# A change to a kernel

A Trainium2 kernel in raw Bass. Each change is traced through the code before it is run; then its result is given, and at the end why.

## The inputs

From the reference program:

~~~python
D_MODEL = 1024
BATCH = 1
SEQ = 512
DEPTH = 2
N_META = 16
GRID_W = 64
EPS = 1e-6
MLA_HEADS = D_MODEL // 128
MLA_NOPE = 64
MLA_ROPE = 32
MLA_V = 64
MLA_Q_RANK = D_MODEL // 4
MLA_KV_RANK = D_MODEL // 8
ROPE_THETA = 10000.0
Q_BLOCK = 128
NAT_HEADS = D_MODEL // 128
NAT_DIM = 64
WIN_ROWS = 8
WIN_COLS = 16
HY_WIDTH = D_MODEL // 2
HY_ORDER = 2
HY_SHORT = 3
HY_BANDS = 16
HY_EMB = 1 + 2 * HY_BANDS
HY_FFN = 64
HY_DIRS = 2
HY_TARGET = 1e-2
HY_MIN_RATE = math.log(1.0 / HY_TARGET) / 1.5
HY_MAX_RATE = math.log(1.0 / HY_TARGET) / 0.3
CF_WIDTH = D_MODEL // 2
CF_KERNEL = 31
MOE_GROUPS = 4
MOE_EXPERTS = 8
MOE_TOPK = 2
MOE_HIDDEN = D_MODEL // 4
A_IN_SIZES = (MLA_Q_RANK, MLA_KV_RANK, MLA_ROPE, NAT_HEADS * NAT_DIM, NAT_HEADS * NAT_DIM, NAT_HEADS * NAT_DIM)
A_OUT_WIDTH = MLA_HEADS * MLA_V + NAT_HEADS * NAT_DIM
C_IN_WIDTH = (HY_ORDER + 1) * HY_WIDTH + 2 * CF_WIDTH
C_OUT_WIDTH = HY_WIDTH + CF_WIDTH
~~~

The reference program's inputs, by name, type and shape:

~~~text
x: float32 [1, 512, 1024]
meta_tokens: float32 [16, 1024]
norm_mix: float32 [2, 1024]
norm_ffn: float32 [2, 1024]
norm_final: float32 [1024]
a_w_in: float32 [1, 1024, 1952]
mla_q_norm: float32 [1, 256]
mla_w_uq: float32 [1, 256, 768]
mla_kv_norm: float32 [1, 128]
mla_w_ukv: float32 [1, 128, 1024]
nat_rpb: float32 [1, 8, 15, 31]
a_w_out: float32 [1, 1024, 1024]
c_w_in: float32 [1, 1024, 2560]
hy_short_w: float32 [1, 3, 1536]
hy_short_b: float32 [1, 1536]
hy_ffn_w1: float32 [1, 33, 64]
hy_ffn_b1: float32 [1, 64]
hy_ffn_w2: float32 [1, 64, 64]
hy_ffn_b2: float32 [1, 64]
hy_ffn_w3: float32 [1, 64, 2048]
hy_sin_freq: float32 [1, 64]
hy_log_decay: float32 [1, 2, 2, 512]
hy_bias: float32 [1, 2, 512]
cf_dw_w: float32 [1, 31, 512]
cf_dw_b: float32 [1, 512]
cf_ln_g: float32 [1, 512]
cf_ln_b: float32 [1, 512]
c_w_out: float32 [1, 1024, 1024]
moe_w_group: float32 [2, 1024, 4]
moe_b_group: float32 [2, 4]
moe_w_router: float32 [2, 4, 1024, 8]
moe_b_router: float32 [2, 4, 8]
moe_w1: float32 [2, 4, 8, 1024, 256]
moe_w3: float32 [2, 4, 8, 1024, 256]
moe_w2: float32 [2, 4, 8, 256, 1024]
~~~

## The kernel

This version passes the check below. Parts that the changes do not touch are left out, as marked.

~~~python
import math
from contextlib import ExitStack
import numpy as np
import concourse.bass as bass
from concourse import mybir
F32 = mybir.dt.float32
I32 = mybir.dt.int32
ALU = mybir.AluOpType
ACT = mybir.ActivationFunctionType
AX = mybir.AxisListType
P = 128
D = 1024
KC = D // P
META = 16
SEQ = 512
T = META + SEQ
HT = T // 2
NT = 5
EPS = 1e-6
HEADS = 8
NOPE, ROPE, VD = 64, 32, 64
QK = NOPE + ROPE
QR, KVR = 256, 128
# ... lines 24 to 30 stand in the diff
HYC = HYW // P
CFK = 31
PAD31 = CFK // 2
HY_EMB, HY_FFN = 33, 64
NFFT = 2 * T
NF = T + 1
FC = 5
# ... lines 38 to 43 left out
def time_cols(t):
    return slice(META + P * t, META + P * t + P) if t < 4 else slice(0, META)
def tile_cols(t):
    return slice(P * t, P * t + rows_of(t))
class Chain:
    def __init__(self, sem):
        self.sem, self.n = sem, 0
    def link(self, eng, ins):
        self.n += 1
        ins.then_inc(self.sem, 1)
        eng.wait_ge(self.sem, self.n)
def build(nc, A):
    top = ExitStack()
    def sem(name):
        return top.enter_context(nc.semaphore(name))
    reused = {}
    def sem_again(name):
        if name not in reused:
            reused[name] = sem(name)
        return reused[name]
    def clear(*sems):
        for s in sems:
            nc.gpsimd.sem_clear(s)
    def scope_alloc(scope):
        def alloc(name, shape, dt=F32):
            return scope.enter_context(nc.sbuf_tensor(name, shape, dt))
        return alloc
    with top:
        sb = scope_alloc(top)
        ps = top.enter_context(nc.psum_tensor("ps", [P, 8, 512], F32))
        flat = ps[:, :, :].rearrange("p a b -> p (a b)")
        def pair(s, rows=slice(0, P)):
            return ps[rows, 2 * s:2 * s + 2, 0:HT]
        def halves(ap):
            return ap.rearrange("p (a b) -> p a b", a=2)
        h = sb("h", [P, NT, D])
        ident = sb("ident", [P, P])
        ones = sb("ones", [P, P])
# ... lines 82 to 110 stand in the diff
            s_tp, s_ea, s_ed = sem_again("norm_turned"), sem_again("norm_act_copied"), sem_again("norm_dve_copied")
            with ExitStack() as scope:
                al = scope_alloc(scope)
                gbc = al(f"{tag}_gbc", [P, D])
                ssq, ms, rt, rs = (al(f"{tag}_{n}", [P, NT]) for n in ("ssq", "ms", "rt", "rs"))
                with nc.Block() as block:
                    @block.sync
                    def _(sp):
                        sp.dma_start(gbc[:, :], gain).then_inc(s_gain, 16)
# ... lines 120 to 155 left out
                    def _(pe):
                        if yT is None:
                            return
                        for t in range(NT):
                            r = rows_of(t)
                            pe.wait_ge(s_xn, t + 1)
                            xc = xn[0:r, t, :].rearrange("p (q c) -> p c q", c=KC)
                            for half in range(2):
                                if t == 4:
                                    pe.wait_ge(s_ed if half else s_ea, 1)
                                bank = (2 * t + half) % 8
                                for c in range(4):
                                    last = pe.transpose(ps[:, bank, c * P:c * P + r], xc[:, 4 * half + c, :], ident[0:r, 0:r])
                                last.then_inc(s_tp, 1)
            clear(s_gain, s_set, s_sq, s_ms, s_rt, s_xn, s_tp, s_ea, s_ed)
# ... lines 171 to 183 stand in the diff
                        for k in range(KC):
                            last = pe.matmul(ps[0:rows_of(t), j % 8, :], chunk(k)[:, cols(t)], wo[:, k, n * 512:(n + 1) * 512],
                                             start=k == 0, stop=k == KC - 1)
# ... lines 187 to 220 stand in the diff
            lat, late, val = al(tag + "later", [P, P]), al(tag + "later_e", [NE, NE]), al(tag + "valid", [P, NT])
            f4, f8, erow, ecol, xrow = al(tag + "f4", [P, 4]), al(tag + "f8", [P, 8]), al(tag + "erow", [P, NE]), \
                al(tag + "ecol", [NE, 1]), al(tag + "xrow", [NE, NX])
# ... lines 224 to 233 left out
            s_ld, s_lg, s_ga, s_ex, s_M, s_cum, s_nt, s_base, s_ind, s_xe = sems(
# ... lines 235 to 239 left out
            with nc.Block() as block:
# ... lines 241 to 244 left out
                def _(sp):
                    for dst, name in loads:
                        sp.dma_start(dst, A[name]).then_inc(s_ld, 16)
# ... lines 248 to 270 left out
                def _(act):
                    act.wait_ge(s_ga, 1)
                    act.activation(g4[:, :, :], m4[:, :, :], ACT.Exp).then_inc(s_ex, 1)
                    act.wait_ge(s_ga, 2)
                    act.activation(col(EE), col(TMP), ACT.Exp).then_inc(s_ex, 1)
                @block.vector
                def _(dve):
# ... lines 278 to 336 left out
                    dve.tensor_scalar(ntb[:, :], ones[0:NE, :], nt[:, 0:1], None, ALU.mult).then_inc(s_nt, 1)
# ... lines 338 to 348 left out
                    for k, (rk, ex, b) in enumerate(((RK0, EX0, B0), (RK1, EX1, B1))):
                        tt(pr[:, :, :], OH[:, k, :, :], ps[:, 7, 0:NE].unsqueeze(1).to_broadcast([P, NT, NE]), ALU.mult)
                        reduce(col(b), pr[:, :, :], ALU.add)
                        ts(col(b), col(b), float(CAP), float((NE - 1) * CAP), ALU.mult, ALU.add)
                        ts(col(ex), col(ex), float(CAP), None, ALU.mult)
                        ts(col(LT), col(rk), float(CAP), None, ALU.is_lt)
                        tt(col(TMP), col(ex), col(b), ALU.subtract)
                        tt(col(TMP), col(TMP), col(LT), ALU.mult)
                        tt(col(TMP), col(TMP), col(b), ALU.add)
                        tt(col(TM2), col(TMP), col(rk), ALU.add)
                        do(dve.tensor_copy(posi[:, k, :], col(TM2)))
# ... lines 360 to 587 stand in the diff
                            dve.scalar_tensor_tensor(out=h[0:r, t, :], in0=yg[0:r, n, :], scalar=gate[0:r, k, t:t + 1],
# ... lines 589 to 598 stand in the diff
            Vn = al("Vn", [P, NT, HEADS * VD])
            with ExitStack() as scope:
                al = scope_alloc(scope)
                yT = al("yT_a", [P, KC, T])
                with ExitStack() as s2:
                    xn = scope_alloc(s2)("xn_a", [P, NT, D])
                    norm_phase("nrm0", A["norm_mix0"], xn, yT)
# ... lines 606 to 610 left out
                s_w = [sem(f"a1_w{j}_loaded") for j in range(R)]
                s_wnv, s_job, s_ea, s_ed = sem("a1_wnv_loaded"), sem("a1_product"), sem("a1_act_copied"), sem("a1_dve_copied")
                with ExitStack() as s2:
# ... lines 614 to 616 left out
                    with nc.Block() as block:
                        @block.sync
                        def _(sp):
                            for j in range(NJ):
                                if j >= R:
                                    sp.wait_ge(s_job, j - R + 1)
                                sp.dma_start(wr[:, j % R, :, :], A["wa"][j]).then_inc(s_w[j % R], 16)
                                if j == R - 1:
                                    sp.dma_start(wnv[:, :, :], A["wnv"]).then_inc(s_wnv, 16)
# ... lines 626 to 652 left out
                        def _(act):
                            for j in range(0, NJ + NT, 2):
                                copy_out(j, act, act.copy, s_ea)
                        @block.vector
                        def _(dve):
                            for j in range(1, NJ + NT, 2):
                                copy_out(j, dve, dve.tensor_copy, s_ed)
                with ExitStack() as s2:
# ... lines 661 to 677 left out
                    with nc.Block() as block:
                        @block.sync
                        def _(sp):
                            for dst, name in ((wuq[:, :, :], "wuq"), (wsw[:, :, :], "wsw"), (wkn[:, :], "wkn"), (wv[:, :], "wv"),
                                              (gl[:, :], "gl"), (rc[:, :], "rope_cos"), (rsn[:, :], "rope_sin")):
                                sp.dma_start(dst, A[name]).then_inc(s_ld, 16)
# ... lines 684 to 707 left out
                        def _(pool):
                            pool.wait_ge(s_kr, 1)
                            for g in range(HEADS):
                                pool.tensor_copy(kT[NOPE:QK, g, :], kr[NOPE:QK, :]).then_inc(s_kc, 1)
                            pool.wait_ge(s_kc, HEADS)
# ... lines 713 to 752 left out
                        def _(act):
                            act.wait_ge(s_ms, 2)
                            act.activation(sq[:, 0:2, :], mr[:, :, :], ACT.Sqrt).then_inc(s_rt, 1)
                            for g in range(HEADS):
                                act.wait_ge(s_q, g + 1)
                                act.copy(halves(qT[0:NOPE, g, :]), pair(2 * (g % 2), slice(0, NOPE))).then_inc(s_qa, 1)
                            for g in range(HEADS + NT):
                                act.wait_ge(s_k, g + 1)
                                if g < HEADS:
                                    act.copy(halves(kT[0:NOPE, g, :]), pair(g % 4, slice(0, NOPE))).then_inc(s_ka, 1)
# ... lines 763 to 770 stand in the diff
                al = scope_alloc(scope)
                Pb = al("Pb", [P, 2, NT, T])
                PT = al("PT", [P, 2, NT, T])
                tb = al("tb", [P, HEADS, 14, GRID_W])
                mk = al("mk", [P, GRID_W])
                mx, ng, sm, rc = (al(f"at_{n}", [P, 10]) for n in ("mx", "ng", "sm", "rc"))
                s_tb, s_bias, s_sc, s_ng, s_ex, s_rc, s_pn, s_tr, s_te, s_pv, s_me = (sem(f"at_{n}") for n in (
                    "table_loaded", "bias_ready", "scores", "max_ready", "exps", "reciprocal", "normed",
                    "turned", "turned_copied", "pv", "merged"))
                s_cl = sem("at_meta_cleared")
# ... lines 781 to 787 left out
                with nc.Block() as block:
                    @block.sync
                    def _(sp):
                        sp.dma_start(tb[:, :, :, :], A["nat_table"]).then_inc(s_tb, 16)
# ... lines 792 to 797 stand in the diff
                            if n < STEPS:
                                g, t = divmod(n, NT)
                                s, r = n % 2, rows_of(t)
                                if n >= 2:
                                    pe.wait_ge(s_ex, n - 1)
                                if g < HEADS:
                                    for k in range(2):
                                        last = pe.matmul(ps[0:r, 2 * s + k, 0:HT], qT[0:QK, g, time_cols(t)],
# ... lines 806 to 814 left out
                                last.then_inc(s_sc, 1)
# ... lines 816 to 841 left out
                    def _(dve):
# ... lines 843 to 847 left out
                        for n in range(STEPS + LAG):
                            if n < STEPS:
# ... lines 850 to 860 left out
                                else:
# ... lines 862 to 870 left out
                                    cols = T if t < 4 else META
# ... lines 872 to 890 left out
                    def _(act):
                        for n in range(STEPS + PVLAG + NT):
                            if n < STEPS:
# ... lines 894 to 898 left out
                                if g < HEADS:
                                    if t == 0 and g >= 2:
                                        act.wait_ge(s_tr, NT * (g - 1))
                                    act.activation(halves(prob(n)), pair(n % 2, slice(0, r)), ACT.Exp, bias=ng[0:r, b:b + 1],
                                                   scale=MLA_SCALE, accum_out=sm[0:r, b:b + 1]).then_inc(s_ex, 1)
                                else:
                                    row = prob(n)[:, 0:T if t < 4 else META]
                                    act.activation(row, row, ACT.Exp, bias=ng[0:r, b:b + 1],
                                                   accum_out=sm[0:r, b:b + 1]).then_inc(s_ex, 1)
                            m = n - LAG - NT
                            if m >= 0 and m % NT == 0 and m // NT < NH:
# ... lines 910 to 912 left out
                                act.copy(halves(mT[o:o + 64, g // 2, :]), pair(3, slice(o, o + 64))).then_inc(s_me, 1)
                    @block.gpsimd
                    def _(pool):
                        for n in range(STEPS):
                            g, t = divmod(n, NT)
                            b = n % 10
# ... lines 919 to 926 stand in the diff
            glu = al("glu", [P, HYC, T + 2 * PAD31])
            cc = al("cc", [P, HYC, T])
            with ExitStack() as scope:
                al = scope_alloc(scope)
                yT = al("yT_c", [P, KC, T])
                with ExitStack() as s2:
                    xn = scope_alloc(s2)("xn_c", [P, NT, D])
# ... lines 934 to 938 left out
                sg = al("c1_sigmoid", [P, 2, T])
                sw = al("short_w", [P, NHY, 3])
                sbias = al("short_b", [P, NHY])
                s_w = [sem(f"c1_w{j}_loaded") for j in range(R)]
                s_ld, s_pad, s_job, s_ea, s_ed, s_cv = (sem(f"c1_{n}") for n in (
                    "short_loaded", "pads_set", "product", "act_copied", "gated", "short_done"))
                with nc.Block() as block:
                    @block.sync
                    def _(sp):
                        sp.dma_start(sw[:, :, :], A["short_w"]).then_inc(s_ld, 16)
                        sp.dma_start(sbias[:, :], A["short_b"]).then_inc(s_ld, 16)
                        for j in range(NJ):
                            if j >= R:
                                sp.wait_ge(s_job, j - R + 1)
                            sp.dma_start(wr[:, j % R, :, :], A["wc"][j]).then_inc(s_w[j % R], 16)
# ... lines 954 to 1009 left out
            with ExitStack() as scope:
# ... lines 1011 to 1013 left out
                CD = al("CD", [P, 2 * FC, HYW])
# ... lines 1015 to 1020 left out
                w3 = al("w3f", [HY_FFN, 4, HYW])
                feat = al("feat", [HY_EMB, T])
                w1 = al("w1f", [HY_EMB, HY_FFN])
                w2 = al("w2f", [HY_FFN, HY_FFN])
# ... lines 1025 to 1034 left out
                s_tp, s_zt, s_sp, s_se, s_ab, s_cx, s_iv, s_z, s_dw = (sem(f"c2_{n}") for n in (
# ... lines 1036 to 1038 left out
                with nc.Block() as block:
# ... lines 1040 to 1044 left out
                    def _(sp):
                        for dst, name in small:
                            sp.dma_start(dst, A[name]).then_inc(s_ld, 16)
                        sp.dma_start(dft[:, :, :], A["dft"]).then_inc(s_ld2, 16)
                        sp.dma_start(idft[:, :, :], A["idft"]).then_inc(s_ld2, 16)
# ... lines 1050 to 1136 left out
                    def _(dve):
# ... lines 1138 to 1163 left out
                        for o in range(2):
# ... lines 1165 to 1181 left out
                            for m in range(FC):
                                bank = 2 * (m % 2)
# ... lines 1184 to 1189 left out
                                C, Dm = CD[:, m, :], CD[:, FC + m, :]
# ... lines 1191 to 1206 left out
            with ExitStack() as scope:
                al = scope_alloc(scope)
                wo = al("wo_c", [P, KC, D])
                s_wo = sem("c5_w_loaded")
                with ExitStack() as s2:
# ... lines 1212 to 1216 left out
                    with nc.Block() as block:
                        @block.sync
                        def _(sp):
                            sp.dma_start(lg[:, :, :], A["ln_gb"]).then_inc(s_ld, 16)
                            load_out_weights(sp, wo, A["c_w_out"], s_wo)
                        @block.tensor
                        def _(pe):
                            for n in range(2):
                                for c in range(HYC):
                                    last = pe.matmul(ps[:, n, 0:HT], ones[:, :], cc[:, c, n * HT:(n + 1) * HT], start=c == 0, stop=c == HYC - 1)
                            last.then_inc(s_s1, 1)
                            pe.wait_ge(s_sq, 1)
                            for n in range(2):
                                for c in range(HYC):
                                    last = pe.matmul(ps[:, 2 + n, 0:HT], ones[:, :], sq[:, c, n * HT:(n + 1) * HT], start=c == 0, stop=c == HYC - 1)
                            last.then_inc(s_s2, 1)
                        @block.vector
                        def _(dve):
# ... lines 1235 to 1238 left out
                            dve.tensor_tensor(sq[:, :, :], cc[:, :, :], cc[:, :, :], ALU.mult).then_inc(s_sq, 1)
# ... lines 1240 to 1243 left out
                            dve.tensor_tensor(cc[:, :, :], cc[:, :, :], bc, ALU.mult).then_inc(s_xc, 1)
                        @block.scalar
                        def _(act):
                            act.wait_ge(s_ms, 1)
                            act.activation(rt[:, :], mu[:, :], ACT.Sqrt).then_inc(s_rt, 1)
                            act.wait_ge(s_ld, 16)
                            act.wait_ge(s_xc, 1)
                            for c in range(HYC):
# ... lines 1252 to 1259 stand in the diff
            s_out = sem("output_stored")
            with nc.Block() as block:
                @block.sync
                def _(sp):
                    for t in range(4):
                        sp.dma_start(A["out"][0, P * t:P * t + P, :], xn[:, t, :]).then_inc(s_out, 16)
                    sp.wait_ge(s_out, 64)
# ... lines 1267 to 1272 stand in the diff
    c, s = np.cos(ang), np.sin(ang)
    t["rope_cos"] = np.tile(np.concatenate([c, c]), (4, 1))
    t["rope_sin"] = np.tile(np.concatenate([-s, s]), (4, 1))
# ... lines 1276 to 1310 left out
def lay_out(x):
    a = dict(tables())
    by_chunk = lambda w: w.reshape(P, KC, -1, P).transpose(2, 0, 1, 3)
    cols = lambda v: v.reshape(-1, P).T
# ... lines 1315 to 1334 left out
    half, qc = np.divmod(np.arange(P), GRID_W)
# ... lines 1336 to 1371 left out
~~~

## The check

Each version is built for the chip and then run in the instruction-level simulator with its race detector on. The run must end, and the outputs must be finite and agree with the reference within bounds. A version can fail by a data race, a semaphore race, a deadlock, NaN or inf, wrong values, a read of memory that it has not written, or a refusal by the build. The simulator fills memory that was never written with NaN and refuses most reads of bytes that still belong to an earlier tile. The race detector takes semaphore waits and drains, with what follows from them, as order. Queue order serves between TensorE's matmuls and transposes, except in the row-tile case below; on another engine it does not order a compute instruction's write after an earlier compute instruction's read, whatever the distance. It also counts as data races, when nothing orders them, two engines on one PSUM bank and 32-partition quadrant, reads included; two matmuls from different row tiles of one tiling mode into one bank and quadrant; and two Pool instructions in which different Q7 cores both read or both write the same 16 partitions, the cores being counted from each operand's start partition. A wait on an engine's compute instruction covers its earlier compute instructions. Most reads of SBUF or PSUM bytes last written under another tensor's name are refused, padding included.

## Change 1, to the kernel above

~~~diff
--- before.py
+++ after.py
@@ -24,7 +24,8 @@
 WIN_ROWS, WIN_COLS, GRID_W = 8, 16, 64
 GROUPS, EXPERTS, HID = 4, 8, 256
 NE = GROUPS * EXPERTS
-CAP = 96
+CAP = 64
+RING = 4
 NX = (2 * T - 1) // CAP
 SLOTS = (NE + NX) * CAP
 HYW = 512
@@ -82,29 +83,23 @@
         dve_chain, act_chain = Chain(sem("dve_chain")), Chain(sem("act_chain"))
         xs = nc.dram_tensor("xs_rows", [SLOTS, D], F32).ap()
         ys = nc.dram_tensor("ys_rows", [SLOTS, D], F32).ap()
-        s_in, s_one, s_zero, s_clear = sem("inputs_loaded"), sem("ones_set"), sem("zeros_set"), sem("slots_cleared")
-        with ExitStack() as scope:
-            zeros = scope_alloc(scope)("zeros", [CAP, D])
-            with nc.Block() as block:
-                @block.sync
-                def _(sp):
-                    sp.dma_start(h[:, 0:4, :], A["x"].rearrange("b (t p) d -> p (b t) d", p=P)).then_inc(s_in, 16)
-                    sp.dma_start(h[0:META, 4, :], A["meta_tokens"]).then_inc(s_in, 16)
-                    sp.dma_start(ident[:, :], A["ident"]).then_inc(s_in, 16)
-                    sp.wait_ge(s_in, 48)
-                @block.vector
-                def _(dve):
-                    dve.memset(zeros[:, :], 0.0).then_inc(s_zero, 1)
-                    dve.memset(ones[:, :], 1.0).then_inc(s_one, 1)
-                    dve.wait_ge(s_one, 1)
-                @block.scalar
-                def _(act):
-                    act.wait_ge(s_zero, 1)
-                    for n in range(SLOTS // CAP):
-                        act.dma_start(xs[n * CAP:(n + 1) * CAP, :], zeros[:, :]).then_inc(s_clear, 16)
-                    for n in range(NE, NE + NX):
-                        act.dma_start(ys[n * CAP:(n + 1) * CAP, :], zeros[:, :]).then_inc(s_clear, 16)
-                    act.wait_ge(s_clear, 16 * (NE + 2 * NX))
+        s_in, s_one, s_clear = sem("inputs_loaded"), sem("ones_set"), sem("slots_cleared")
+        with nc.Block() as block:
+            @block.sync
+            def _(sp):
+                sp.dma_start(h[:, 0:4, :], A["x"].rearrange("b (t p) d -> p (b t) d", p=P)).then_inc(s_in, 16)
+                sp.dma_start(h[0:META, 4, :], A["meta_tokens"]).then_inc(s_in, 16)
+                sp.dma_start(ident[:, :], A["ident"]).then_inc(s_in, 16)
+                sp.wait_ge(s_in, 48)
+            @block.vector
+            def _(dve):
+                dve.memset(ones[:, :], 1.0).then_inc(s_one, 1)
+                dve.wait_ge(s_one, 1)
+        def clear_slots(eng):
+            rows = [xs[n:n + P, :] for n in range(0, SLOTS, P)] + [ys[n:n + P, :] for n in range(NE * CAP, SLOTS, P)]
+            for r in rows:
+                eng.dma_start(r, A["zeros"]).then_inc(s_clear, 16)
+            eng.wait_ge(s_clear, 16 * len(rows))
         def norm_phase(tag, gain, xn, yT):
             s_gain, s_set, s_sq, s_ms, s_rt, s_xn = (sem_again(f"norm_{n}") for n in (
                 "gain_loaded", "ssq_set", "squares_summed", "mean_ready", "root_ready", "xn_ready"))
@@ -171,13 +166,16 @@
         def load_out_weights(sp, wo, w, s_wo):
             for k in range(KC):
                 sp.dma_start(wo[:, k, :], w[k * P:(k + 1) * P, :]).then_inc(s_wo, 16)
-        def out_phase(tag, chunk, wo, s_wo, cols):
+        def out_phase(tag, chunk, wo, s_wo, cols, tiles, prefetch):
             s_job, s_add = sem(f"{tag}_product"), sem(f"{tag}_added")
             with nc.Block() as block:
+                @block.sync
+                def _(sp):
+                    prefetch(sp)
                 @block.tensor
                 def _(pe):
                     pe.wait_ge(s_wo, 16 * KC)
-                    for j in range(2 * NT):
+                    for j in range(2 * tiles):
                         t, n = divmod(j, 2)
                         if j >= 8:
                             pe.wait_ge(s_add, j - 7)
@@ -187,34 +185,51 @@
                         last.then_inc(s_job, 1)
                 @block.vector
                 def _(dve):
-                    for j in range(2 * NT):
+                    for j in range(2 * tiles):
                         t, n = divmod(j, 2)
                         r = rows_of(t)
                         hh = h[0:r, t, n * 512:(n + 1) * 512]
                         dve.wait_ge(s_job, j + 1)
                         dve.tensor_tensor(hh, hh, ps[0:r, j % 8, :], ALU.add).then_inc(s_add, 1)
-                    dve.wait_ge(s_add, 2 * NT)
-        def moe_phase(L):
+                    dve.wait_ge(s_add, 2 * tiles)
+        def expert_weights(L, ring_scope):
             W = [A[n][L].rearrange("g e a b -> (g e) a b") for n in ("moe_w1", "moe_w3", "moe_w2")]
             W1, W3 = (w.rearrange("e (p c) f -> e p c f", c=KC) for w in W[0:2])
             W2 = W[2].rearrange("e (p c) n -> e p c n", c=2)
+            def ral(name, shape):
+                return ring_scope.enter_context(nc.sbuf_tensor(f"m{L}_{name}", shape, F32, side="right"))
+            w1, w3, w2 = ral("w1", [P, RING, KC, HID]), ral("w3", [P, RING, KC, HID]), ral("w2", [P, RING, 2, D])
+            s_w13 = [sem_again(f"moe_w13_{r}") for r in range(RING)]
+            s_w2 = [sem_again(f"moe_w2_{r}") for r in range(RING)]
+            def load_w13(sp, e, r, sm=None):
+                sp.dma_start(w1[:, r, :, :], W1[e]).then_inc(sm or s_w13[r], 16)
+                sp.dma_start(w3[:, r, :, :], W3[e]).then_inc(sm or s_w13[r], 16)
+            def load_w2(sp, e, r, sm=None):
+                sp.dma_start(w2[:, r, :, :], W2[e]).then_inc(sm or s_w2[r], 16)
+            def prefetch(sp):
+                for r in range(RING):
+                    load_w13(sp, r, r)
+                    load_w2(sp, r, r)
+            return w1, w3, w2, s_w13, s_w2, load_w13, load_w2, prefetch
+        def moe_phase(L, weights, ring_scope, tiles):
             tag = f"m{L}_"
             def sems(*names):
                 return [sem_again("moe_" + n) for n in names]
             with ExitStack() as moe:
                 al = scope_alloc(moe)
-                xn = al(tag + "xn", [P, NT, D])
                 gate = al(tag + "gate", [P, 2, NT])
                 posi = al(tag + "posi", [P, 2, NT], I32)
                 xe = al(tag + "extra", [1, NX + 1], I32)
                 with ExitStack() as scope:
                     al = scope_alloc(scope)
+                    xn = al(tag + "xn", [P, NT, D])
                     yT = al(tag + "yT", [P, KC, T])
                     norm_phase(f"nrm{2 * L + 1}", A[f"norm_ffn{L}"], xn, yT)
                     route_phase(L, tag, sems, al, yT, gate, posi, xe)
-                scatter_phase(tag, xn, posi)
-                expert_phase(tag, sems, W1, W3, W2, xe)
-                combine_phase(tag, sems, gate, posi)
+                    scatter_phase(tag, xn, posi, tiles)
+                expert_phase(tag, sems, weights, xe)
+                ring_scope.close()
+                combine_phase(tag, sems, gate, posi, tiles)
         def route_phase(L, tag, sems, al, yT, gate, posi, xe):
             NL = GROUPS + NE
             wr, br = al(tag + "wr", [P, KC, NL]), al(tag + "br", [P, NL])
@@ -360,228 +375,224 @@
                     dve.wait_ge(s_xe, 1)
                     do(dve.tensor_copy(xe[:, :], ps[0:1, 6, 0:NX + 1]))
             clear(s_ld, s_lg, s_ga, s_ex, s_M, s_cum, s_nt, s_base, s_ind, s_xe)
-        def scatter_phase(tag, xn, posi):
+        def scatter_phase(tag, xn, posi, tiles):
             s_sc = sem(tag + "rows_scattered")
             with nc.Block() as block:
                 @block.gpsimd
                 def _(pool):
-                    for t in range(NT):
+                    for t in range(tiles):
                         for k in range(2):
                             r = rows_of(t)
                             pool.indirect_dma_start(xs[:, :], bass.IndirectOffsetOnAxis(posi[0:r, k, t:t + 1], 0),
                                                     xn[0:r, t, :], None).then_inc(s_sc, 16)
-                    pool.wait_ge(s_sc, 2 * NT * 16)
-        def expert_phase(tag, sems, W1, W3, W2, xe):
+                    pool.wait_ge(s_sc, 2 * tiles * 16)
+        def expert_phase(tag, sems, weights, xe):
+            w1, w3, w2, s_w13, s_w2, load_w13, load_w2, _ = weights
             with ExitStack() as scope:
                 al = scope_alloc(scope)
-                w1, w3 = al(tag + "w1", [P, 2, KC, HID]), al(tag + "w3", [P, 2, KC, HID])
-                w2 = al(tag + "w2", [P, 2, 2, D])
-                xg = al(tag + "xg", [CAP, 2, D])
+                xg = al(tag + "xg", [CAP, RING, D])
                 xgT = al(tag + "xgT", [P, KC, CAP])
-                sg, hd = al(tag + "sg", [CAP, HID]), al(tag + "hd", [CAP, HID])
+                sg, hd = al(tag + "sg", [P, HID]), al(tag + "hd", [CAP, HID])
                 hT = al(tag + "hT", [P, 2, CAP])
-                yb = al(tag + "yb", [CAP, 2, D])
-                s_w13 = list(sems("w13_0", "w13_1"))
-                s_w2 = list(sems("w2_0", "w2_1"))
-                s_x = list(sems("x_0", "x_1"))
-                s_yo = list(sems("y_out_0", "y_out_1"))
-                s_tx, s_txc, s_ab, s_sg, s_hd, s_th, s_thc, s_y, s_ya, s_yd = sems(
+                yb = al(tag + "yb", [P, 2, D // 2])
+                s_x = sems(*(f"x_{r}" for r in range(RING)))
+                s_yo = sems("y_out_0", "y_out_1")
+                s_tx, s_txc, s_ab, s_sg, s_hd, s_th, s_thc, s_y, s_yd = sems(
                     "x_turned", "xT_copied", "hidden_products", "silu_done", "hidden_ready", "hidden_turned", "hT_copied",
-                    "y_product", "y_act_copied", "y_dve_copied")
+                    "y_product", "y_copied")
                 s_ew, s_ex, s_eo = sems("extra_weights", "extra_x", "extra_y_out")
-                C = slice(0, CAP)
-                def turn_x(pe, u):
-                    xc = xg[:, u, :].rearrange("p (q c) -> p c q", c=KC)
+                C, UP = slice(0, CAP), slice(CAP, 2 * CAP)
+                Q = NE // RING
+                def turn_x(pe, r, sm=None, value=None):
+                    if value is not None:
+                        value = value if isinstance(value, int) else pe.snap(value)
+                    pe.wait_ge(s_x[r], 16)
+                    if value is not None:
+                        pe.wait_ge(sm or s_x[r], value)
+                    xc = xg[:, r, :].rearrange("p (q c) -> p c q", c=KC)
                     for c in range(KC):
-                        last = pe.transpose(ps[:, c // 4, (c % 4) * CAP:(c % 4 + 1) * CAP], xc[:, c, :], ident[C, C])
+                        last = pe.transpose(ps[:, 0, c * CAP:(c + 1) * CAP], xc[:, c, :], ident[C, C])
                     last.then_inc(s_tx, 1)
-                def hidden(pe, w, bank, u):
+                def hidden(pe, r, bank):
                     for c in range(KC):
-                        last = pe.matmul(ps[C, bank, 0:HID], xgT[:, c, :], w[:, u, c, :], start=c == 0, stop=c == KC - 1)
-                    return last
-                def turn_hidden(pe):
+                        pe.matmul(ps[C, bank, 0:HID], xgT[:, c, :], w1[:, r, c, :], start=c == 0, stop=c == KC - 1)
+                        last = pe.matmul(ps[UP, bank, 0:HID], xgT[:, c, :], w3[:, r, c, :], start=c == 0, stop=c == KC - 1)
+                    last.then_inc(s_ab, 1)
+                def turn_hidden(pe, value):
+                    value = value if isinstance(value, int) else pe.snap(value)
+                    pe.wait_ge(s_hd, 1)
+                    pe.wait_ge(s_hd, value)
                     hc = hd[:, :].rearrange("p (q c) -> p c q", c=2)
                     for c in range(2):
-                        last = pe.transpose(ps[:, 4, c * CAP:(c + 1) * CAP], hc[:, c, :], ident[C, C])
+                        last = pe.transpose(ps[:, 1, c * CAP:(c + 1) * CAP], hc[:, c, :], ident[C, C])
                     last.then_inc(s_th, 1)
-                def output(pe, u):
-                    for n in range(2):
-                        for c in range(2):
-                            last = pe.matmul(ps[C, 5 + n, :], hT[:, c, :], w2[:, u, c, n * 512:(n + 1) * 512], start=c == 0, stop=c == 1)
+                def output(pe, r):
+                    for c in range(2):
+                        pe.matmul(ps[C, 5, :], hT[:, c, :], w2[:, r, c, 0:512], start=c == 0, stop=c == 1)
+                        last = pe.matmul(ps[UP, 5, :], hT[:, c, :], w2[:, r, c, 512:D], start=c == 0, stop=c == 1)
                     last.then_inc(s_y, 1)
-                def pe_step(pe, e, q, u, first=False, last=False):
+                def pe_step(pe, e, q, r, last=False):
                     pe.wait_ge(s_txc, e + 1)
-                    pe.wait_ge(s_w13[u], 32 * (q + 1))
-                    if not first:
-                        pe.wait_ge(s_hd, e)
-                    hidden(pe, w1, 2, u)
-                    if not first:
-                        turn_hidden(pe)
-                    hidden(pe, w3, 3, u).then_inc(s_ab, 1)
+                    pe.wait_ge(s_w13[r], 32 * (q + 1))
+                    hidden(pe, r, 2 + r % 2)
+                    turn_hidden(pe, e)
                     if not last:
-                        pe.wait_ge(s_x[1 - u], 16 * (q + 1 + u))
-                        turn_x(pe, 1 - u)
-                    if not first:
-                        pe_output(pe, e, q - 1 + u, 1 - u)
-                def pe_output(pe, e, q, u):
+                        n = (r + 1) % RING
+                        turn_x(pe, n, value=16 * (q + (2 if n == 0 else 1)))
+                    pe_output(pe, e, q if r else q - 1, (r - 1) % RING)
+                def pe_output(pe, e, q, r):
                     pe.wait_ge(s_thc, e)
-                    pe.wait_ge(s_w2[u], 16 * (q + 1))
-                    pe.wait_ge(s_ya, e)
+                    pe.wait_ge(s_w2[r], 16 * (q + 1))
                     pe.wait_ge(s_yd, e)
-                    output(pe, u)
+                    output(pe, r)
                 def copy_xT(act, e):
                     act.wait_ge(s_tx, e + 1)
-                    act.copy(xgT[:, :, :].rearrange("p (a c) n -> p a (c n)", a=2), ps[:, 0:2, 0:4 * CAP]).then_inc(s_txc, 1)
-                def silu(act, e):
+                    act.copy(xgT[:, :, :].rearrange("p c n -> p (c n)"), ps[:, 0, :]).then_inc(s_txc, 1)
+                def silu(act, e, bank):
                     act.wait_ge(s_ab, e + 1)
-                    act.activation(sg[:, :], ps[C, 2, 0:HID], ACT.Silu).then_inc(s_sg, 1)
-                def hide(dve, e):
+                    act.activation(sg[UP, :], ps[C, bank, 0:HID], ACT.Silu).then_inc(s_sg, 1)
+                def store_y(act, e, u, sm):
+                    act.wait_ge(s_yd, e + 2)
+                    for n, part in enumerate((C, UP)):
+                        act.dma_start(slot_rows(ys, e)[:, n * 512:(n + 1) * 512], yb[part, u, :]).then_inc(sm, 16)
+                def hide(dve, e, bank):
                     dve.wait_ge(s_sg, e + 1)
-                    dve.tensor_tensor(hd[:, :], sg[:, :], ps[C, 3, 0:HID], ALU.mult).then_inc(s_hd, 1)
+                    dve.tensor_tensor(hd[:, :], sg[UP, :], ps[UP, bank, 0:HID], ALU.mult).then_inc(s_hd, 1)
                 def copy_hT(dve, e):
                     dve.wait_ge(s_th, e + 1)
-                    dve.tensor_copy(hT[:, :, :].rearrange("p a b -> p (a b)"), ps[:, 4, 0:2 * CAP]).then_inc(s_thc, 1)
-                def load_w13(sp, e, u, sm):
-                    sp.dma_start(w1[:, u, :, :], W1[e]).then_inc(sm, 16)
-                    sp.dma_start(w3[:, u, :, :], W3[e]).then_inc(sm, 16)
-                def load_w2(sp, e, u, sm):
-                    sp.dma_start(w2[:, u, :, :], W2[e]).then_inc(sm, 16)
+                    dve.tensor_copy(hT[:, :, :].rearrange("p a b -> p (a b)"), ps[:, 1, 0:2 * CAP]).then_inc(s_thc, 1)
+                def copy_y(dve, e, u):
+                    dve.wait_ge(s_y, e + 1)
+                    dve.tensor_copy(yb[:, u, :], ps[:, 5, :]).then_inc(s_yd, 1)
                 def slot_rows(buf, e):
                     return buf[bass.ds(e * CAP, CAP), :]
                 with nc.Block() as block:
                     @block.sync
                     def _(sp):
-                        def load_x(e, u, sm):
-                            sp.dma_start(xg[:, u, :], slot_rows(xs, e)).then_inc(sm, 16)
-                        for e in range(2):
-                            load_x(e, e, s_x[e])
-                            load_w13(sp, e, e, s_w13[e])
-                            load_w2(sp, e, e, s_w2[e])
-                        with sp.Fori(0, NE // 2 - 1) as i:
-                            for u in range(2):
-                                sp.wait_ge(s_tx, 2 * i + u + 1)
-                                load_x(2 * i + 2 + u, u, s_x[u])
-                                sp.wait_ge(s_ab, 2 * i + u + 1)
-                                load_w13(sp, 2 * i + 2 + u, u, s_w13[u])
-                                sp.wait_ge(s_y, 2 * i + u + 1)
-                                load_w2(sp, 2 * i + 2 + u, u, s_w2[u])
+                        def load_x(e, r, sm):
+                            sp.dma_start(xg[:, r, :], slot_rows(xs, e)).then_inc(sm, 16)
+                        for r in range(RING):
+                            load_x(r, r, s_x[r])
+                        with sp.Fori(0, Q - 1) as i:
+                            for r in range(RING):
+                                e = RING * i + RING + r
+                                sp.wait_ge(s_tx, RING * i + r + 1)
+                                load_x(e, r, s_x[r])
+                                sp.wait_ge(s_ab, RING * i + r + 1)
+                                load_w13(sp, e, r)
+                                sp.wait_ge(s_y, RING * i + r + 1)
+                                load_w2(sp, e, r)
                         n_extra = sp.value_load(xe[0:1, 0:1], min_val=0, max_val=NX)
                         with sp.If(n_extra > 0):
-                            with sp.Fori(0, n_extra) as j:
-                                sp.wait_ge(s_y, NE + j)
-                                load_x(NE + j, 0, s_ex)
-                                e = sp.value_load(xe[0:1, bass.ds(j + 1, 1)], min_val=0, max_val=NE - 1)
-                                load_w13(sp, e, 0, s_ew)
-                                load_w2(sp, e, 0, s_ew)
+                            sp.wait_ge(s_y, NE - RING + 1)
+                            e = sp.value_load(xe[0:1, 1:2], min_val=0, max_val=NE - 1)
+                            load_x(NE, 0, s_ex)
+                            load_w13(sp, e, 0, s_ew)
+                            load_w2(sp, e, 0, s_ew)
+                            with sp.If(n_extra > 1):
+                                with sp.Fori(1, n_extra) as j:
+                                    sp.wait_ge(s_y, NE + j)
+                                    e = sp.value_load(xe[0:1, bass.ds(j + 1, 1)], min_val=0, max_val=NE - 1)
+                                    load_x(NE + j, 0, s_ex)
+                                    load_w13(sp, e, 0, s_ew)
+                                    load_w2(sp, e, 0, s_ew)
+                            with sp.Else():
+                                sp.nop()
                     @block.tensor
                     def _(pe):
-                        pe.wait_ge(s_x[0], 16)
                         turn_x(pe, 0)
-                        pe_step(pe, 0, 0, 0, first=True)
-                        with pe.Fori(0, NE // 2 - 1) as i:
-                            pe_step(pe, 2 * i + 1, i, 1)
-                            pe_step(pe, 2 * i + 2, i + 1, 0)
-                        pe_step(pe, NE - 1, NE // 2 - 1, 1, last=True)
-                        pe.wait_ge(s_hd, NE)
-                        turn_hidden(pe)
-                        pe_output(pe, NE, NE // 2 - 1, 1)
+                        pe.wait_ge(s_txc, 1)
+                        pe.wait_ge(s_w13[0], 32)
+                        hidden(pe, 0, 2)
+                        turn_x(pe, 1)
+                        with pe.Fori(0, Q - 1) as i:
+                            for k in range(RING):
+                                r = (k + 1) % RING
+                                pe_step(pe, RING * i + k + 1, i + (k + 1) // RING, r)
+                        for e in range(NE - RING + 1, NE):
+                            pe_step(pe, e, Q - 1, e % RING, last=e == NE - 1)
+                        turn_hidden(pe, NE)
+                        pe_output(pe, NE, Q - 1, RING - 1)
                         n_extra = pe.value_load(xe[0:1, 0:1], min_val=0, max_val=NX)
                         with pe.If(n_extra > 0):
                             with pe.Fori(0, n_extra) as j:
+                                turn_x(pe, 0, s_ex, 16 * (j + 1))
+                                pe.wait_ge(s_txc, NE + j + 1)
                                 pe.wait_ge(s_ew, 48 * (j + 1))
-                                pe.wait_ge(s_ex, 16 * (j + 1))
-                                turn_x(pe, 0)
-                                pe.wait_ge(s_txc, NE + j + 1)
-                                hidden(pe, w1, 2, 0)
-                                hidden(pe, w3, 3, 0).then_inc(s_ab, 1)
-                                pe.wait_ge(s_hd, NE + j + 1)
-                                turn_hidden(pe)
+                                hidden(pe, 0, 2)
+                                turn_hidden(pe, NE + j + 1)
                                 pe.wait_ge(s_thc, NE + j + 1)
-                                pe.wait_ge(s_ya, NE + j + 1)
                                 pe.wait_ge(s_yd, NE + j + 1)
                                 output(pe, 0)
-                    def copy_y(eng, copy, e, u, half, done):
-                        eng.wait_ge(s_y, e + 1)
-                        copy(yb[:, u, half * 512:(half + 1) * 512], ps[C, 5 + half, :]).then_inc(done, 1)
                     @block.scalar
                     def _(act):
-                        act.sem_inc(s_ya, 1)
-                        copy_xT(act, 0)
-                        def act_step(e, q, u, first=False, last=False):
-                            silu(act, e)
+                        def act_step(e, r, last=False):
+                            act.wait_ge(s_hd, e)
+                            silu(act, e, 2 + r % 2)
                             if not last:
                                 copy_xT(act, e + 1)
-                            if not first:
-                                copy_prev(e, q - 1 + u, 1 - u)
-                        def store_y(e, u, sm):
-                            act.wait_ge(s_ya, e + 2)
-                            act.wait_ge(s_yd, e + 2)
-                            act.dma_start(slot_rows(ys, e), yb[:, u, :]).then_inc(sm, 16)
-                        def copy_prev(e, q, u, waits=True):
-                            if waits:
-                                act.wait_ge(s_yo[u], 16 * q)
-                            copy_y(act, act.copy, e - 1, u, 0, s_ya)
-                            store_y(e - 1, u, s_yo[u])
-                        act_step(0, 0, 0, first=True)
-                        silu(act, 1); copy_xT(act, 2); copy_prev(1, 0, 0, False)
-                        silu(act, 2); copy_xT(act, 3); copy_prev(2, 0, 1, False)
-                        with act.Fori(1, NE // 2 - 1) as i:
-                            act_step(2 * i + 1, i, 1)
-                            act_step(2 * i + 2, i + 1, 0)
-                        act_step(NE - 1, NE // 2 - 1, 1, last=True)
-                        copy_prev(NE, NE // 2 - 1, 1)
+                            store_y(act, e - 1, (r - 1) % 2, s_yo[(r - 1) % 2])
+                        copy_xT(act, 0)
+                        silu(act, 0, 2)
+                        copy_xT(act, 1)
+                        with act.Fori(0, Q - 1) as i:
+                            for k in range(RING):
+                                act_step(RING * i + k + 1, (k + 1) % RING)
+                        for e in range(NE - RING + 1, NE):
+                            act_step(e, e % RING, last=e == NE - 1)
+                        store_y(act, NE - 1, 1, s_yo[1])
                         for u in range(2):
-                            act.wait_ge(s_yo[u], 16 * (NE // 2))
+                            act.wait_ge(s_yo[u], 16 + 32 * (NE // 2))
                         n_extra = act.value_load(xe[0:1, 0:1], min_val=0, max_val=NX)
                         with act.If(n_extra > 0):
                             with act.Fori(0, n_extra) as j:
                                 copy_xT(act, NE + j)
-                                silu(act, NE + j)
-                                copy_y(act, act.copy, NE + j, 0, 0, s_ya)
-                                store_y(NE + j, 0, s_eo)
-                                act.wait_ge(s_eo, 16 * (j + 1))
+                                act.wait_ge(s_hd, NE + j)
+                                silu(act, NE + j, 2)
+                                store_y(act, NE + j, 0, s_eo)
+                                act.wait_ge(s_eo, 32 * (j + 1))
                     @block.vector
                     def _(dve):
                         dve.sem_inc(s_yd, 1)
-                        def dve_step(e, q, u, waits=True):
+                        for u in range(2):
+                            dve.sem_inc(s_yo[u], 16)
+                        hide(dve, 0, 2)
+                        with dve.Fori(0, Q - 1) as i:
+                            for k in range(RING):
+                                e = RING * i + k + 1
+                                hide(dve, e, 2 + (k + 1) % 2)
+                                copy_hT(dve, e - 1)
+                                dve.wait_ge(s_yo[k % 2], 16 + 32 * (RING // 2 * i + k // 2))
+                                copy_y(dve, e - 1, k % 2)
+                        for e in range(NE - RING + 1, NE + 1):
+                            if e < NE:
+                                hide(dve, e, 2 + e % 2)
                             copy_hT(dve, e - 1)
-                            hide(dve, e)
-                            if waits:
-                                dve.wait_ge(s_yo[1 - u], 16 * (q - 1 + u))
-                            copy_y(dve, dve.tensor_copy, e - 1, 1 - u, 1, s_yd)
-                        hide(dve, 0)
-                        dve_step(1, 0, 1, False)
-                        dve_step(2, 1, 0, False)
-                        with dve.Fori(1, NE // 2 - 1) as i:
-                            dve_step(2 * i + 1, i, 1)
-                            dve_step(2 * i + 2, i + 1, 0)
-                        dve_step(NE - 1, NE // 2 - 1, 1)
-                        copy_hT(dve, NE - 1)
-                        dve.wait_ge(s_yo[1], 16 * (NE // 2 - 1))
-                        copy_y(dve, dve.tensor_copy, NE - 1, 1, 1, s_yd)
+                            dve.wait_ge(s_yo[(e - 1) % 2], 16 + 32 * ((e - 1) // 2))
+                            copy_y(dve, e - 1, (e - 1) % 2)
                         n_extra = dve.value_load(xe[0:1, 0:1], min_val=0, max_val=NX)
                         with dve.If(n_extra > 0):
                             with dve.Fori(0, n_extra) as j:
-                                hide(dve, NE + j)
+                                hide(dve, NE + j, 2)
                                 copy_hT(dve, NE + j)
-                                copy_y(dve, dve.tensor_copy, NE + j, 0, 1, s_yd)
-            clear(*s_w13, *s_w2, *s_x, *s_yo, s_tx, s_txc, s_ab, s_sg, s_hd, s_th, s_thc, s_y, s_ya, s_yd, s_ew, s_ex, s_eo)
-        def combine_phase(tag, sems, gate, posi):
+                                copy_y(dve, NE + j, 0)
+            clear(*s_w13, *s_w2, *s_x, *s_yo, s_tx, s_txc, s_ab, s_sg, s_hd, s_th, s_thc, s_y, s_yd, s_ew, s_ex, s_eo)
+        def combine_phase(tag, sems, gate, posi, tiles):
             with ExitStack() as scope:
-                yg = scope_alloc(scope)(tag + "yg", [P, 2 * NT, D])
+                yg = scope_alloc(scope)(tag + "yg", [P, 2 * tiles, D])
                 s_add, = sems("rows_added")
-                s_g = [sem(f"{tag}gather{n}") for n in range(2 * NT)]
+                s_g = [sem(f"{tag}gather{n}") for n in range(2 * tiles)]
                 with nc.Block() as block:
                     @block.gpsimd
                     def _(pool):
-                        for n in range(2 * NT):
+                        for n in range(2 * tiles):
                             t, k = divmod(n, 2)
                             r = rows_of(t)
                             pool.indirect_dma_start(yg[0:r, n, :], None, ys[:, :],
                                                     bass.IndirectOffsetOnAxis(posi[0:r, k, t:t + 1], 0)).then_inc(s_g[n], 16)
                     @block.vector
                     def _(dve):
-                        for n in range(2 * NT):
+                        for n in range(2 * tiles):
                             t, k = divmod(n, 2)
                             r = rows_of(t)
                             dve.wait_ge(s_g[n], 16)
@@ -589,10 +600,13 @@
                                                      in1=h[0:r, t, :], op0=ALU.mult, op1=ALU.add).then_inc(s_add, 1)
                             dve.wait_ge(s_add, n + 1)
             clear(s_add)
-        with ExitStack() as attn:
-            al = scope_alloc(attn)
+        with ExitStack() as last:
+          al = scope_alloc(last)
+          mT = al("mT", [P, KC, T])
+          with ExitStack() as attn:
             qkT = al("qkT", [P, 2 * HEADS, T])
             qT, kT = qkT[:, 0:HEADS, :], qkT[:, HEADS:2 * HEADS, :]
+            al = scope_alloc(attn)
             Vm = al("Vm", [P, NT, HEADS * VD])
             nqT = al("nqT", [P, 4, T])
             nkT = al("nkT", [P, 4, T])
@@ -763,8 +777,6 @@
                                 else:
                                     t = g - HEADS
                                     act.copy(Vm[0:rows_of(t), t, :], ps[0:rows_of(t), 2 * (g % 4), :]).then_inc(s_ka, 1)
-            al = scope_alloc(attn)
-            mT = al("mT", [P, KC, T])
             wo = qkT[:, :, :].rearrange("p a b -> p (a b)")[:, 0:KC * D].rearrange("p (k n) -> p k n", k=KC)
             s_wo = sem("a4_w_loaded")
             with ExitStack() as scope:
@@ -792,6 +804,7 @@
                         sp.dma_start(mk[:, :], A["nat_mask"]).then_inc(s_tb, 16)
                         sp.wait_ge(s_sc, HEADS * NT)
                         load_out_weights(sp, wo, A["a_w_out"], s_wo)
+                        clear_slots(sp)
                     @block.tensor
                     def _(pe):
                         for n in range(STEPS + PVLAG + NT):
@@ -919,8 +932,10 @@
                             row = prob(n)[:, 0:T if g < HEADS or t < 4 else META]
                             pool.wait_ge(s_rc, n + 1)
                             pool.tensor_scalar(row, row, rc[0:rows_of(t), b:b + 1], None, ALU.mult).then_inc(s_pn, 1)
-            out_phase("a4", lambda k: mT[:, k, :], wo, s_wo, tile_cols)
-        moe_phase(0)
+          ring = ExitStack()
+          weights = expert_weights(0, ring)
+          out_phase("a4", lambda k: mT[:, k, :], wo, s_wo, tile_cols, NT, weights[-1])
+        moe_phase(0, weights, ring, NT)
         with ExitStack() as conv:
             al = scope_alloc(conv)
             hy = al("hy", [P, 3 * HYC, T])
@@ -1252,8 +1267,10 @@
                                 act.activation(cc[:, c, :], cc[:, c, :], ACT.Silu, bias=lg[:, 1, c:c + 1],
                                                scale=lg[:, 0, c:c + 1]).then_inc(s_out, 1)
                             act.wait_ge(s_out, HYC)
-                out_phase("c5", lambda k: hy[:, k, :] if k < HYC else cc[:, k - HYC, :], wo, s_wo, time_cols)
-        moe_phase(1)
+                ring = ExitStack()
+                weights = expert_weights(1, ring)
+                out_phase("c5", lambda k: hy[:, k, :] if k < HYC else cc[:, k - HYC, :], wo, s_wo, time_cols, NT - 1, weights[-1])
+        moe_phase(1, weights, ring, NT - 1)
         with ExitStack() as scope:
             xn = scope_alloc(scope)("xn_out", [P, NT, D])
             norm_phase("nrm4", A["norm_final"], xn, None)
@@ -1267,6 +1284,7 @@
 def tables():
     t = {}
     t["ident"] = np.eye(P, dtype=np.float32)
+    t["zeros"] = np.zeros((P, D))
     pos = np.arange(T, dtype=np.float32)
     inv = (np.float32(10000.0) ** (-np.arange(0, ROPE, 2, dtype=np.float32) / ROPE)).astype(np.float32)
     ang = (inv[:, None] * pos[None, :]).astype(np.float32)
~~~

### Trace

Step 1. Hunks in order.
- Constants: CAP 96 to 64, RING 4. NX = 1055 // 64 = 16; SLOTS = 48·64 = 3072.
- Start: the `zeros` tile, `s_zero` and the ACT block are removed; `clear_slots` copies from `A["zeros"]`.
- `out_phase`: `tiles` and a sync program running `prefetch`.
- `expert_weights`: w1, w3, w2 rings on the right side of SBUF, `moe_w13_r`, `moe_w2_r`.
- `moe_phase`: xn is inner, and scatter moves inside its scope.
- `expert_phase`: banks 0, 1, 2/3, 5; xg, xgT, sg, hd, hT, yb; `s_ya` removed; new loops on all engines.
- `combine_phase`: `tiles`.
- Attention: mT and qkT in scope `last`, others in `attn`.
- `clear_slots(sp)` after the weights load; layer calls with NT and NT - 1; `t["zeros"]`.

Step 2. Clearing. xs gets 3072/128 = 24 DMAs, ys rows 2048 to 3071 get 8, so the wait is 16·32 = 512 and all are of [128, 1024]. They run on SP in the attention block, before any scatter. `np.zeros((P, D))` is float64 on the host while xs is F32. Whether `lay_out` converts is in left-out lines, so no verdict rests on it. In layer 1 the unscattered slots hold zeros or layer 0 rows, all finite.

Step 3. Is `wo` still allocated in the a4 `out_phase`? `al = scope_alloc(last)` is in force when `qkT = al(...)` runs; the switch to `attn` comes two lines later. So qkT and mT live until `last` closes, after `out_phase`. The view reads bytes written under qkT.

Step 4. Space. The ring is 3·32768 = 98304 bytes. At c5: h 20480, ident and ones 1024, hy 25344, glu 8928, cc 8448, wo 32768. With the ring the visible sum is 195296 of about 212992 bytes, leaving about 17 KiB for unseen names. In the expert phase xg is 16 KiB and the rest under 10 KiB, beside h and the ring. This fits. Combine opens yg (40 KiB) only after `ring_scope.close()`.

Step 5. Dropping tile 4 in layer 1. c5 uses `time_cols`, whose tile 4 is META; the output stores tiles 0 to 3. h tile 4 stays finite for the norm and the route. Scatter waits 2·4·16 = 128 for eight DMAs. Counts agree.

Step 6. New operand placements. `hidden` writes C (partitions 0 to 63) and UP (64 to 127) of one bank, alternating two start groups. The Trainium skill's PSUM page says `first_mm` clears bank × written quadrants, so the groups in quadrants 0-1 and 2-3 do not clear each other. Eight transposes of 64 columns fill exactly 512 columns of bank 0. In `hide` both inputs start at partition 64, and only one is in PSUM. `yb` takes columns 0 to 511 on C and 512 to 1023 on UP, and `store_y` writes them back the same way.

Step 7. PSUM reuse. Bank 5: output(e-1) waits `s_yd >= e`; with the initial 1 that means copies through e-2. Bank 2/3: hidden(e) follows `turn_hidden(pe, e-1)` of the previous step, which waited `s_hd >= e-1`, so hide(e-2), and silu(e-2) before it, are over. Bank 1: turn_hidden(e-1) follows the previous `pe.wait_ge(s_thc, e-1)`. Bank 0: turn_x(e+1) follows `s_txc >= e+1`. All hold.

Step 8. SBUF reuse of xgT, hT, sg. copy_xT(e+1) needs `s_tx >= e+2`, raised after hidden(e) on TensorE. copy_hT(e-1) needs `s_th >= e`, raised after output(e-2). silu(e) has `act.wait_ge(s_hd, e)`, so hide(e-1) has read sg.

Step 9. SBUF reuse of hd, which has one slot. Who keeps hide(e) from overwriting hd while turn_hidden(e-1) reads it? Before the change PE ran `hidden(pe, w1, 2, u)`, then `turn_hidden(pe)`, then `hidden(pe, w3, 3, u).then_inc(s_ab, 1)`, so `s_ab = e+1` implied that hd had been read. DVE also ran `copy_hT(dve, e - 1)` before `hide(dve, e)`. Now `pe_step` runs `hidden(pe, r, 2 + r % 2)`, which itself ends with `last.then_inc(s_ab, 1)`, and only then `turn_hidden(pe, e)`. DVE runs `hide(dve, e, ...)` first and `copy_hT(dve, e - 1)` after it.

Step 10. First trip by hand. PE: hidden(0) makes s_ab 1, turn_x(1). ACT: silu(0) makes s_sg 1. DVE: hide(0) writes hd, s_hd 1. PE step e = 1: hidden(1) makes s_ab 2; then turn_hidden waits `s_hd >= 1` and reads hd in two transposes, s_th becoming 1. ACT step 1: `s_hd >= 1` is met, `s_ab >= 2` is met, silu(1) makes s_sg 2. DVE: hide(1) waits only `s_sg >= 2` and writes hd[0:64, 0:256]. Nothing in that path includes s_th; the first DVE wait on s_th is in copy_hT(0), after hide(1). The read by turn_hidden(0) and the write by hide(1) are unordered.

Step 11. Could an earlier DVE wait imply it at a middle trip, e = 10? Before hide(10), DVE has done copy_hT(8) (`s_th >= 9`) and copy_y(8) (`s_y >= 9`). output(8) is issued in PE step 9, before hidden(10) and turn_hidden(9). s_ab = 11 covers PE through hidden(10) only. turn_hidden(9) raises s_th to 10, which hide(10) never needs. At e = 31 the same holds. Time separates the two in practice through silu, but no wait does.

Step 12. Remaining places. s_yo: DVE adds 16, each store adds 32, and the last wait is 16 + 32·16 = 528 after 16 stores per u. copy_y(e-1) waits 16 + 32·((e-1)//2), matching the prior store of that slot. SP refills wait on s_tx, s_ab and s_y of the slot's old user. Loop counts: 7·4 = 28 steps plus e = 29, 30, 31, with expert 0 ahead. No cycle appears. The extra loop is serial: hide(32+j) needs hidden(32+j), issued after turn_hidden(31+j).

Step 13. Weighing. The hd write-after-read is unordered on every step of both layers, and the detector judges by ordering, so it should show on any schedule. The host dtype of `zeros` and the unseen space are only possible earlier refusals. The forecast is a data race on hd between VectorE's hide(e) and TensorE's turn_hidden(e-1), first at e = 1 in layer 0.

Verdict before the run: it fails with a data race (chance of passing: 6 in 100).

### Result

The version failed with a data race.

~~~text
RaceCondition: Single-core race (core 0)
WRITE(m0_hd) without proper synchronization with prior op READ(m0_hd) which is PE instruction #1324, but this WRITE is only synchronized with PE instructions through #1323.
Prior Instruction I-4129 :  PE Matmult wait:S[moe_hidden_ready]>=R[PE_tmp_4126] out=[dt.float32@ps_set+512:[[4096, 128], [1, 64]]] in=[dt.float32@ident_set:[[128, 64], [1, 64]], dt.float32@m0_hd_set:[[256, 64], [2, 128]]] start_tensor_calc=True stop_tensor_calc=True is_transpose=True tile_size=(64, 128) tile_position=(0, 0) 
Current Instruction I-4657 : DVE TensorTensor wait:S[moe_silu_done]>=R[DVE_tmp_4654] out=[dt.float32@m0_hd_set:[[256, 64], [1, 256]]] in=[dt.float32@m0_sg_set+16384:[[256, 64], [1, 256]], dt.float32@ps_set+263680:[[4096, 64], [1, 256]]] op=AluOpType.mult  update:S[moe_hidden_ready]++1
~~~

## Trying a fix

Steps 9 to 11 found this fault. PE I-4129 is a `turn_hidden` transpose reading `m0_hd`, PE #1324; DVE I-4657 is the `hide` multiply writing `m0_hd`. Its `moe_silu_done` wait orders it only after PE #1323, the last matmul of `hidden`, one instruction short.

~~~diff
--- before.py
+++ after.py
@@ -561,12 +561,12 @@
                             for k in range(RING):
                                 e = RING * i + k + 1
+                                copy_hT(dve, e - 1)
                                 hide(dve, e, 2 + (k + 1) % 2)
-                                copy_hT(dve, e - 1)
                                 dve.wait_ge(s_yo[k % 2], 16 + 32 * (RING // 2 * i + k // 2))
                                 copy_y(dve, e - 1, k % 2)
                         for e in range(NE - RING + 1, NE + 1):
+                            copy_hT(dve, e - 1)
                             if e < NE:
                                 hide(dve, e, 2 + e % 2)
-                            copy_hT(dve, e - 1)
                             dve.wait_ge(s_yo[(e - 1) % 2], 16 + 32 * ((e - 1) // 2))
                             copy_y(dve, e - 1, (e - 1) % 2)
~~~

`copy_hT(e - 1)` waits for `s_th >= e`, so both reads by `turn_hidden` are over before `hide(e)` writes hd, in the loop and in the tail. No cycle arises: `turn_hidden(e - 1)` needs `hide(e - 1)`, finished one step earlier. Counts and space stay the same. The remaining risk is a fault that this early stop hid in later loops, the extra experts, the combine or layer 1. Chance of passing: 77 in 100.

The patched version passed the check.

The run confirms that the new order passes the whole check, later loops and layer 1 included; the patched version was not run on a chip. It cures the fault and gives up the overlap of `hide(e)` with `turn_hidden(e - 1)`. "one instruction short" is false: two transposes read `hd`, and #1324 is the first. No run tested the loop and tail hunks singly. The extra loop needs no mending.

## Why change 1 failed

The rule is the check's: a write must be ordered, by waits or drains and what follows from them, after an earlier read of the same bytes on another engine. The kernel before was protected twice: `turn_hidden` ran before the matmul carrying `s_ab`, and `copy_hT`, with its wait on `s_th`, ran before `hide`. The order is missing on a chip too; whether the two accesses would meet there was not run.

The trace in hindsight. The forecast was right, for the right cause; steps 9 to 11 decided it. Recounted and matching: 32 clearing DMAs and 512, 195296 bytes, 528 for `s_yo`, 28 loop steps plus 29, 30, 31, and at e = 10 `s_th >= 9` against the 10 needed.

The claim in step 11 that time separates the accesses was an estimate. "First at e = 1" is likely; the message shows layer 0 and loop code. The host dtype of `zeros` and the unseen SBUF names rested on left-out lines; the patched version passed, so neither is a fault under this check.

To carry over. When a completion semaphore comes to fire before a read that used to precede it, list every buffer whose reuse leaned on that semaphore. Also check whether the next writer's wait for the reader still comes before the write once the consumer's calls are reordered.
